# A change to a kernel

A Trainium2 kernel in raw Bass. Each change is traced through the code before it is run; then its result is given, and at the end why.

## The inputs

From the reference program:

~~~python
D_MODEL = 1024
BATCH = 1
SEQ = 256
DEPTH = 2
PLE_DIM = 256
SC_WIDTH = 512
SC_CONV = 3
GLA_HEADS = 4
GLA_DK = 64
GLA_DV = 128
GLA_GATE_RANK = 16
GLA_TAU = 16.0
GLA_CHUNK = 64
MLA_HEADS = 4
MLA_NOPE = 128
MLA_ROPE = 64
MLA_V = 128
MLA_Q_RANK = 256
MLA_KV_RANK = 128
ROPE_THETA = 10000.0
Q_BLOCK = 128
N_GROUPS = 8
EXPERTS_PER_GROUP = 8
N_EXPERTS = N_GROUPS * EXPERTS_PER_GROUP
TOP_K = 2
EXPERT_HIDDEN = 256
MOE_BLOCK = 128
DN_ALPHA = (2 * DEPTH) ** 0.25
DN_BETA = (8 * DEPTH) ** -0.25
LN_EPS = 1e-5
RMS_EPS = 1e-6
GLA_QK = GLA_HEADS * GLA_DK
GLA_VW = GLA_HEADS * GLA_DV
MLA_QK = MLA_NOPE + MLA_ROPE
MLA_VW = MLA_HEADS * MLA_V
IN_SPLIT_SIZES = (SC_WIDTH, SC_WIDTH, SC_WIDTH,
                  GLA_QK, GLA_QK, GLA_VW, GLA_GATE_RANK, GLA_VW,
                  MLA_Q_RANK, MLA_KV_RANK, MLA_ROPE,
                  D_MODEL, D_MODEL, D_MODEL)
BR_WIDTH = SC_WIDTH + GLA_VW + MLA_VW
kernel_name = "hybrid_conv_gla_mla_hmoe_deepnorm"
~~~

The reference program's inputs, by name, type and shape:

~~~text
x: float32 [1, 256, 1024]
p: float32 [2, 1, 256, 256]
positions: int32 [1, 256]
ln0_g: float32 [1024]
ln0_b: float32 [1024]
w_in: float32 [2, 1024, 6608]
w_conv: float32 [2, 3, 512]
w_gla_gate: float32 [2, 16, 256]
b_gla_gate: float32 [2, 256]
gla_norm_g: float32 [2, 128]
mla_q_norm_g: float32 [2, 256]
mla_kv_norm_g: float32 [2, 128]
w_uq: float32 [2, 256, 768]
w_ukv: float32 [2, 128, 1024]
w_br: float32 [2, 1536, 1024]
w_o: float32 [2, 1024, 1024]
ln1_g: float32 [2, 1024]
ln1_b: float32 [2, 1024]
w_grp: float32 [2, 1024, 8]
b_grp: float32 [2, 8]
w_exp: float32 [2, 1024, 8, 8]
b_exp: float32 [2, 8, 8]
w_gate: float32 [2, 64, 1024, 256]
w_up: float32 [2, 64, 1024, 256]
w_down: float32 [2, 64, 256, 1024]
ln2_g: float32 [2, 1024]
ln2_b: float32 [2, 1024]
w_ple_gate: float32 [2, 1024, 1024]
b_ple_gate: float32 [2, 1024]
w_ple_up: float32 [2, 256, 1024]
ln3_g: float32 [2, 1024]
ln3_b: float32 [2, 1024]
~~~

## The kernel

This version passes the check below. Parts that the changes do not touch are left out, as marked.

~~~python
from contextlib import ExitStack
import numpy as np
import concourse.bass as bass
from concourse import mybir
F32 = mybir.dt.float32
I32 = mybir.dt.int32
U32 = mybir.dt.uint32
ALU = mybir.AluOpType
ACT = mybir.ActivationFunctionType
AX = mybir.AxisListType
D, SEQ, DEPTH, PLE = 1024, 256, 2, 256
T, K = SEQ // 128, D // 128
# ... lines 13 to 16 left out
NG, EPG, NE, HID = 8, 8, 64, 256
# ... lines 18 to 20 left out
NLG = NG + NE
# ... lines 22 to 29 left out
RING = 12
SLOT = 2048
GROUPS = NE // 4
OVER = 16
ALLG = GROUPS + OVER // 4
# ... lines 35 to 52 left out
UNITS = ["lat0", "lat1", "gr0", "gr1", "gqk0", "gqk1", "gv0", "gv1", "uq", "ukv", "ab0", "ab1", "ac0", "ac1",
# ... lines 54 to 57 left out
MOE0 = len(UNITS)
MOE_UNITS = ALLG * 12
TAIL = ["p", "pup", "pgw00", "pgw01", "pgw10", "pgw11", "bple", "ln2", "ln3"]
TAIL0 = MOE0 + MOE_UNITS
PER_LAYER = TAIL0 + len(TAIL)
OVERG = OVER // 4
MID = GROUPS // 2
LAST_DOWN = range(MOE0 + 12 * (ALLG - 1) + 8, MOE0 + 12 * ALLG)
SIG, MERGED, EARLY, LATE, XSLOT = RING + 1, RING, RING + 2, RING + 8, RING + 9
SLOTS = RING + 10
def split_runs(slots):
    runs, n = [], 0
    for end in (4, 8, 10, 12):
        while n < end:
            m, step = n + 1, None
            while m < end and XSLOT not in (slots[m - 1], slots[m]) and (slots[m] < RING) == (slots[n] < RING):
                d = slots[m] - slots[m - 1]
# ... lines 75 to 77 left out
            runs.append((n, m))
            n = m
    return runs
def loaded_singly(s, n):
    return s == 0 or (s == 1 and n < 10) or MID <= s < MID + OVERG or (s == ALLG - 1 and n >= 8)
def plan():
    order, last, landings, over_landings, layers = list(range(RING)), {}, {}, {}, []
    last[order[-1]], landings[order[-1]] = 0, 1
    for L in range(DEPTH):
        r = [order[(MOE0 + i) % RING] for i in range(RING)]
# ... lines 88 to 90 left out
        runs = [split_runs(gate[i] + up[i] + down[i]) for i in range(2)]
        slots = [order[q % RING] for q in range(MOE0)]
        for s in range(ALLG):
            slots += gate[s % 2] + up[s % 2] + down[s % 2]
        slots += [r[0], r[1], r[2], r[3], r[4], r[5], r[7], r[8], r[9]]
        prev, land, over = [], [], []
        for i in range(RING, SLOTS):
            last[i] = None
        for q, slot in enumerate(slots):
            prev.append(last.get(slot))
            last[slot] = 1 + L * PER_LAYER + q
            table = over_landings if MOE0 + 12 * MID <= q < MOE0 + 12 * (MID + OVERG) else landings
            s, n = divmod(q - MOE0, 12)
            if 0 <= s < ALLG:
                n0, n1 = next(run for run in runs[s % 2] if run[0] <= n < run[1])
                leader = slots[q - n + n0]
                if n == n0 or loaded_singly(s, n):
# ... lines 108 to 110 left out
                if n == n1 - 1:
                    land[q - n + n0], over[q - n + n0] = land[q], over[q]
# ... lines 113 to 118 left out
        layers.append(dict(slots=slots, prev=prev, land=land, over=over, carried=carried, runs=runs))
    return layers
PLAN = plan()
SMALL_LOADS = 17
IDLE = {"first LayerNorm": 2, "first x": 1, "first xT": 0, "router": 0, "second LayerNorm": 6, "last hidden": 4, "last weights": 1, "last down": 1}
ROUND_LINKS, OVER_LINKS, TABLE_LINKS = 0, 0, 15
PAIRS = (MID - 2) // 2
def build(nc, a):
    ctx = ExitStack()
    with ctx:
        def sb(name, shape, dt=F32):
            return ctx.enter_context(nc.sbuf_tensor(name, shape, dt))
        def sem(name):
            return ctx.enter_context(nc.semaphore(name))
# ... lines 133 to 140 left out
        iota = sb("iota", [128, NE])
# ... lines 142 to 251 left out
        NR = 4 * (ALLG + 1)
        rankx = v2(area(T * NR), T, NR)
        wx = v2(area(T * NR), T, NR)
        by_group = v2(0, T, NE)
        nov = v2(area(NE), NE)
        cum = v2(area(NE), NE)
        ov = v2(area(4 * OVER), 4, OVER)
        cnt = v2(area(NE), NE)
# ... lines 260 to 278 left out
        ps = ctx.enter_context(nc.psum_tensor("ps", [128, 8, 512], F32))
        full = [sem(f"job_full{p}") for p in range(4)]
        free = [sem(f"job_free{p}") for p in range(4)]
        leaders = {layer["slots"][MOE0 + 12 * s + n0] for layer in PLAN for s in range(2) for n0, n1 in layer["runs"][s]}
        landed = {i: sem(f"landed{i}") for i in range(SLOTS) if i < RING or i in leaders}
        over_landed = {i: sem(f"over_landed{i}") for i in sorted(leaders)}
        ring_free = sem("ring_free")
# ... lines 286 to 299 left out
            "ya_ready max0_ready exp0_ready "
            "soft0_ready max1_ready exp1_ready soft1_ready o_squares "
            "xp0_ready xp_ready gexp_ready etop_ready over_ready table_ready "
            "alpha_ready acc_begun router_sums_ready "
            "first_rv silu_ready_rs cs_ready ang_ready").split()}
        dve_steps = sem("dve_steps")
        for n in DVE_STEPS:
            ev[n] = dve_steps
        ws_ready, xs_ready = sem("weight_sums"), sem("x_sums")
        rv_full, rv_read = sem("rv_products"), sem("rv_products_read")
        cx_full, cx_read = sem("cx_products"), sem("cx_products_read")
        product_full, product_read = sem("product_full"), sem("product_read")
        branch_full, branch_read = sem("branch_products"), sem("branch_products_read")
        branch_ws, ys_ready = sem("branch_weight_sums"), sem("y_sums")
        sig_ready = sem("sig_ready")
        gate_summed, merged_ready = sem("gate_summed"), sem("merged_ready")
        sig_used, pgs_sig = sem("sig_used"), sem("ple_sigmoid")
        P_ready, gathered, xg_a, xg_d = sem("P_ready"), sem("gathered"), sem("xg_by_act"), sem("xg_by_dve")
        pwt_full, pwt_ready = sem("pwt_full"), sem("pwt_ready")
        h_full, silu_ready, h_ready = sem("h_full"), sem("silu_ready"), sem("h_ready")
        ht_full, ht_ready = sem("ht_full"), sem("ht_ready")
        y_low, y_full, y_ready, y_high = sem("y_low_full"), sem("y_full"), sem("y_ready"), sem("y_high")
        combined, last_parts = sem("combined"), sem("last_down_third_quarter")
        last_quarter, low_combined = sem("last_down_quarter"), sem("low_combined")
        out_done = sem("out_done")
        last_half, out_half = sem("last_half"), sem("out_half")
        last_low = sem("last_product_low")
        passed = sem("waits_passed")
        power_in, power_out = sem("power_in"), sem("power_out")
        eps_added, mixed = sem("eps_added"), sem("mixed")
        second_logits, first_P = sem("second_logits"), sem("first_P")
        gathered_low = sem("gathered_low")
        first_half, first_evicted, last_gain = sem("first_x_low_normalised"), sem("first_xT_evicted"), sem("last_gain_in_psum")
        wo_low, gain_ready, x1T_low = sem("last_output_low"), sem("gain_in_psum"), sem("x1T_first_copied")
        second_rank = sem("second_rank")
        half_gate, early_gate = sem("half_first_gate_read"), sem("third_gate_low_landed")
        weights_ready = sem("weights_ready")
        def bank(p, i=0):
            return 2 * (p % 4) + i
        def job(name):
            n = JOBS.index(name)
            return n % 4, len([j for j in JOBS[n % 4:n:4] if j != "none"])
        def pair(name):
            p = job(name)[0]
            return ps[:, 2 * p:2 * p + 2, :].rearrange("p a b -> p (a b)")
        def half(name, i):
            return ps[:, 2 * job(name)[0] + i, :]
        def place(h):
            return 2 * (h % 2) + h // 2
        def block_of(t, h):
            return 4 * (h % 2) + 2 * t + h // 2
        def wait_full(eng, name, L):
            p, i = job(name)
            eng.wait_ge(full[p], L * JOBS_OF[p] + (i + 1))
        def wait_free(eng, name, L):
            p, i = job(name)
            eng.wait_ge(free[p], L * JOBS_OF[p] + (i + 1))
        def wait_read(eng, name, L):
            p, i = job(name)
            eng.wait_ge(free[p], L * JOBS_OF[p] + (i + 2))
        def unit_pos(name):
            return UNITS.index(name) if name in UNITS else TAIL0 + TAIL.index(name)
        def slot_ap(i):
            if i < RING:
                return ring[:, i, :]
            if i == XSLOT:
                return x.rearrange("p t d -> p (t d)")
            o = slot0 + SLOT * (i - RING)
            return S[:, o:o + SLOT]
        def run_ap(slots):
            step = slots[1] - slots[0] if len(slots) > 1 else 1
            if slots[0] < RING:
                return ring[:, slots[0]:slots[-1] + 1:step, :]
            if slots[0] == XSLOT:
                return slot_ap(XSLOT).unsqueeze(1)
            o = RING
            return v2(slot0, 9, SLOT)[:, slots[0] - o:slots[-1] - o + 1:step, :]
        def run_of(L, s, n):
            return next(run for run in PLAN[L]["runs"][s % 2] if run[0] <= n < run[1])
        def leader_of(L, s, n):
            return PLAN[L]["slots"][MOE0 + 12 * s + run_of(L, s, n)[0]]
        def unit(name, L):
            return slot_ap(PLAN[L]["slots"][unit_pos(name)])
        def wait_unit(eng, name, L):
            q = unit_pos(name)
            eng.wait_ge(landed[PLAN[L]["slots"][q]], 16 * PLAN[L]["land"][q])
        def wait_ln3(eng, L):
            if L:
                wait_unit(eng, "ln3", L - 1)
            else:
                eng.wait_ge(landed[PLAN[0]["carried"]], 16)
# ... lines 391 to 395 left out
        def alone(eng):
            eng.sem_inc(passed, 1)
# ... lines 398 to 406 left out
        def power(L, what, t=0):
# ... lines 408 to 411 left out
        def _(sp):
            def issue(q, L, src, dst):
                wait_slot(q, L)
                sp.dma_start(dst, src).then_inc(landed[PLAN[L]["slots"][q]], 16)
            def wait_slot(q, L):
                slot, prev = PLAN[L]["slots"][q], PLAN[L]["prev"][q]
                if prev is not None:
                    sp.wait_ge(ring_free, prev + 1)
# ... lines 420 to 430 left out
                elif slot >= RING:
                    reader = unit_pos("wbr_b1" if slot == LATE else f"gate_{BRANCHES[-1]}01")
                    sp.wait_ge(ring_free, 1 + L * PER_LAYER + reader + 1)
            def w_rows(w, L, r0, nk, c0, nc_):
                return w[L:L + 1, r0:r0 + 128 * nk, c0:c0 + nc_].rearrange("l (k p) n -> p (l k) n", p=128)
            def rows_unit(q, L, w, r0, nk, c0, nc_):
                dst = slot_ap(PLAN[L]["slots"][q])[:, 0:nk * nc_].rearrange("p (k n) -> p k n", k=nk)
                issue(q, L, w_rows(w, L, r0, nk, c0, nc_), dst)
            def small_loads(L):
# ... lines 440 to 454 left out
                sp.dma_start(br[:, NG:NLG], a["b_exp"][L:L + 1, :].to_broadcast([128, NE])).then_inc(small, 16)
# ... lines 456 to 460 left out
            for L in range(DEPTH):
                for q, name in enumerate(UNITS):
                    if q == 4:
                        if L == 0:
                            sp.dma_start(slot_ap(PLAN[0]["carried"]), a["ln0"].rearrange("g d -> (g d)").unsqueeze(0)
                                         .to_broadcast([128, 2 * D])).then_inc(landed[PLAN[0]["carried"]], 16)
# ... lines 467 to 482 left out
                    elif name == "ln1":
                        issue(q, L, a["ln1"][L:L + 1, :, :].rearrange("l g d -> l (g d)")
                              .to_broadcast([128, 2 * D]), slot_ap(PLAN[L]["slots"][q]))
                def load(s, n, count, experts, arrived, step=None, skipped=0):
                    q, w = MOE0 + 12 * s + n, (a["w_gate"], a["w_up"], a["w_down"])[n // 4]
                    if loaded_singly(s, n) and PLAN[L]["prev"][q] is None:
                        wait_slot(q, L)
                    else:
                        last_reader = max(PLAN[L]["prev"][q:q + count]) + 1 - skipped
                        sp.wait_ge(ring_free, last_reader if step is None else step + last_reader)
                    alone(sp)
                    src = w[bass.ds(experts[n % 4], count), :, :]
                    src = src.rearrange("e (p k) n -> p e (k n)", k=K if n < 8 else 2)
                    sp.dma_start(run_ap(PLAN[L]["slots"][q:q + count]), src).then_inc(arrived[leader_of(L, s, n)], 16)
                def load_part(m, part, g=None, skipped=0):
                    s = m if m < MID else m + OVERG
                    if g is None:
                        experts = [L * NE + 4 * m + j for j in range(4)]
                    else:
                        experts = [g * 8 + (L * NE + 4 * m + j) for j in range(4)]
                    for n in part:
                        n0, n1 = run_of(L, s, n)
                        if loaded_singly(s, n):
                            load(s, n, 1, experts, landed, None, skipped)
                        elif n == n0:
                            load(s, n, n1 - n0, experts, landed, None if g is None else g * 24, skipped)
                def load_gate_by_halves(m):
                    experts = L * NE + 4 * m
                    for h in range(2):
                        for n0, n1 in [run for run in PLAN[L]["runs"][m % 2] if run[0] < 4]:
                            q = MOE0 + 12 * m + n0
                            if h == 0:
                                sp.wait_ge(half_gate, L + 1)
                            else:
                                sp.wait_ge(ring_free, max(PLAN[L]["prev"][q:q + n1 - n0]) + 1)
                            alone(sp)
                            src = a["w_gate"][experts + n0:experts + n1, :, :].rearrange("e (p k) n -> p e (k n)", k=K)
                            c = slice(1024 * h, 1024 * h + 1024)
                            sp.dma_start(run_ap(PLAN[L]["slots"][q:q + n1 - n0])[:, :, c], src[:, :, c]).then_inc(
                                early_gate if h == 0 else landed[leader_of(L, m, n0)], 16)
                GATE, UP, GATE_UP, DOWN_LO, DOWN_HI = range(4), range(4, 8), range(8), range(8, 10), range(10, 12)
                def load_pairs(m, first=0):
# ... lines 525 to 548 stand in the diff
                        for uu in range(2):
                            es = [sp.value_load(oe[0:1, bass.ds(g * 8 + (4 * uu + j), 1)], min_val=0, max_val=NE - 1)
                                  for j in range(4)]
                            for n in range(12):
                                load(MID + uu, n, 1, [e + L * NE for e in es], over_landed, g * 24)
# ... lines 554 to 568 stand in the diff
                            wait_slot(LAST_DOWN[n], L)
                        slot, e = PLAN[L]["slots"][LAST_DOWN[n]], L * NE + 4 * (GROUPS - 1) + n
                        src = a["w_down"][e:e + 1, :, :].rearrange("e (p c) n -> p c (e n)", c=2)
                        sp.dma_start(slot_ap(slot)[:, D * c + o:D * c + o + size], src[:, c, o:o + size]).then_inc(
                            landed[leader_of(L, ALLG - 1, 8 + n)] if c == 0 else (last_quarter if o else last_parts), 16)
                for i, name in enumerate(TAIL):
                    q = TAIL0 + i
                    if name in ("ln2", "ln3"):
                        issue(q, L, a[name][L:L + 1, :, :].rearrange("l g d -> l (g d)")
                              .to_broadcast([128, 2 * D]), slot_ap(PLAN[L]["slots"][q]))
                    elif name == "p":
                        rows_unit(q, L, a["p"], 0, T, 0, PLE)
                    elif name == "pup":
                        rows_unit(q, L, a["w_ple_up"], 0, 2, 0, D)
                    elif name.startswith("pgw"):
                        rows_unit(q, L, a["w_ple_gate"], 512 * int(name[4]), 4, 512 * int(name[3]), 512)
                    elif name == "bple":
                        issue(q, L, a["b_ple_gate"][L:L + 1, :].to_broadcast([128, D]),
                              slot_ap(PLAN[L]["slots"][q])[:, 0:D])
            for t in range(T):
                for n in range(2):
                    sp.wait_ge(out_half, 2 * t + n + 1)
                    sp.dma_start(a["out"][0, 128 * t:128 * t + 128, 512 * n:512 * n + 512],
                                 x[:, t, 512 * n:512 * n + 512]).then_inc(out_done, 16)
            sp.wait_ge(out_done, 16 * 2 * T)
        @block.gpsimd
        def _(pool):
            for sm in (*free, x_ready):
                pool.sem_inc(sm, 1)
            n = 1
            def c(ins):
                nonlocal n
                n += 1
                ins.then_inc(pool_chain, 1)
# ... lines 603 to 632 left out
            pool.iota(iota[:, :], [[1, NE]], base=0, channel_multiplier=0, allow_small_or_imprecise_dtypes=True)
# ... lines 634 to 650 left out
        def _(pe):
# ... lines 652 to 696 left out
            def flush(ins):
                if pending[0]:
                    ins.then_inc(ring_free, pending[0])
                    pending[0] = 0
            def product(out, lhsT, rhs, more=False, signal=None):
# ... lines 702 to 707 left out
                if signal is not None:
# ... lines 709 to 735 left out
            def tm_quarter(name, unit_names, lhsT, L, t, n, between=None):
                start_job(name, L)
                for k in range(K):
# ... lines 739 to 746 left out
                    if between is not None and k in between:
# ... lines 748 to 750 left out
            keep_clock(ps[:, 7, :].rearrange("p (a n) -> p a n", a=4), IDLE["first LayerNorm"])
            pe.wait_ge(pre_vec, 16)
            pe.transpose(ps[:, 6, 0:16], ln0rows, ident[0:16, 0:16]).then_inc(ln0_full, 1)
            keep_clock(ps[:, 7, :].rearrange("p (a n) -> p a n", a=4), IDLE["first x"])
            transposes_of_x("xT", 0, 0, 0)
            pe.wait_ge(lnT_ready, 1)
            keep_clock(ps[:, 7, :].rearrange("p (a n) -> p a n", a=4), IDLE["first xT"])
            for L in range(DEPTH):
# ... lines 759 to 824 left out
                first = True
                for h in range(MH):
                    for k in range(2):
                        ins = mm(pair("qn")[:, h * SEQ:h * SEQ + SEQ], wuq[:, k, h, 0:NOPE], cqT[:, k, :],
                                 start=(k == 0), stop=(k == 1))
                        if first:
                            flush(ins)
                            first = False
# ... lines 833 to 1117 left out
                def rank_of_first_tile():
                    start_job("rank0", L)
                    once(pe, "asg0_ready", L)
                    end_job("rank0", mm(half("rank0", 0)[:, 0:NE], tri[:, :], asg[:, 0, :], start=True, stop=True))
# ... lines 1122 to 1189 left out
                pe.sem_inc(ring_free, pending[0])
                pending[0] = 0
                r, counts = half("rank", 0)[:, 0:NE], half("rank", 1)[:, 256:256 + NE]
# ... lines 1193 to 1196 left out
                end_job("rank", mm(counts, ones[:, :], asg[:, 1, :], start=False, stop=True, skip_group_check=True))
                begin_acc(1, 1).then_inc(ev["acc_begun"], 1)
                def slot_of(s, n, arrived, count, step):
                    q = MOE0 + 12 * s + n
                    n0, n1 = run_of(L, s, n)
                    if n == n0:
                        turn = 16 * PLAN[L][count][q]
                        each = 16 * (n1 - n0 if count == "over" else 1) * (1 if n < 10 else 2)
                        pe.wait_ge(arrived[leader_of(L, s, n)], turn if isinstance(step, int) else step * each + turn)
                    return slot_ap(PLAN[L]["slots"][q])
                def gather(c, pb):
                    pe.wait_ge(P_ready, c)
                    for k in range(K):
                        for t in range(T):
                            ins = mm(ps[:, k // 4, (k % 4) * 128:(k % 4) * 128 + 128], xT[:, k, 128 * t:128 * t + 128],
                                     Psel[pb][:, t, :], start=(t == 0), stop=(t == T - 1))
                        if k == 3:
                            ins.then_inc(gathered_low, 1)
                    ins.then_inc(gathered, 1)
                def gather_taken(c):
                    pe.wait_ge(xg_a, c)
                    pe.wait_ge(xg_d, c)
                def gate_up(s, arrived, count, step=0, first=False, between=None, taken=None):
                    for i in range(2):
                        w = [slot_of(s, 4 * i + j, arrived, count, step).rearrange("p (k n) -> p k n", k=K)
                             for j in range(4)]
                        for k in range(K):
                            if taken is not None and i == 0 and k % 4 == 0:
                                pe.wait_ge(xg_a if k == 0 else xg_d, taken)
                            for j in range(4):
                                ins = mm(ps[32 * j:32 * j + 32, 2, i * 256:i * 256 + 256],
                                         xgT[:, k, 32 * j:32 * j + 32], w[j][:, k, :],
                                         start=(k == 0), stop=(k == K - 1))
                                if (s, i, k, j) == (0, 0, 3, 3):
                                    ins.then_inc(half_gate, 1)
                                if i == 0 and k == 0 and j == 0 and not first:
                                    ins.then_inc(ring_free, 1)
                                if i == 1 and k == K - 1 and j == 2:
                                    ins.then_inc(ring_free, 3)
                        if i == 0:
                            ins.then_inc(ring_free, 4)
                            if between is not None:
                                between()
                    ins.then_inc(h_full, 1)
                def hidden_transposes(c):
                    pe.wait_ge(h_ready, c)
                    for cc in range(2):
                        ins = pe.transpose(ps[:, 3, 128 * cc:128 * cc + 128], hperm[:, cc, :], ident[:, :])
                        if cc == 0:
                            ins.then_inc(ring_free, 1)
                    ins.then_inc(ht_full, 1)
                def weight_transposes(c, pb):
                    pe.wait_ge(ht_ready, c)
                    pe.wait_ge(weights_ready, c)
                    for t in range(T):
                        ins = pe.transpose(ps[:, 3, 256 + 128 * t:384 + 128 * t], Pw[pb][:, t, :], ident[:, :])
                    ins.then_inc(pwt_full, 1)
                def down(s, arrived, count, step=0, parted=False):
                    if parted:
                        slots = [PLAN[L]["slots"][q] for q in LAST_DOWN]
                        w = [slot_ap(slot).rearrange("p (c n) -> p c n", c=2) for slot in slots]
                        order = [(n, cc) for cc in range(2) for n in range(2)]
                    else:
                        w = [slot_of(s, 8 + j, arrived, count, step).rearrange("p (c n) -> p c n", c=2) for j in range(4)]
                        order = [(n, cc) for n in range(2) for cc in range(2)]
                    for n, cc in order:
                        if parted and (n, cc) == (0, 0):
                            for n0, q in zip(range(8, 12), LAST_DOWN):
                                if n0 == run_of(L, s, n0)[0]:
                                    pe.wait_ge(landed[leader_of(L, s, n0)], 16 * PLAN[L]["land"][q])
                        elif parted and cc == 1:
                            pe.wait_ge((last_parts, last_quarter)[n], 64 * (L + 1))
                        for j in range(4):
                            ins = mm(ps[32 * j:32 * j + 32, n, :], hT[:, cc, 32 * j:32 * j + 32],
                                     w[j][:, cc, n * 512:n * 512 + 512], start=(cc == 0), stop=(cc == 1),
                                     skip_group_check=parted)
                            if n == 1 and cc == 1 and j == 2:
                                ins.then_inc(ring_free, 3)
# ... lines 1275 to 1279 left out
                def combine(c, alone_behind=False):
                    pe.wait_ge(y_ready, c)
                    pe.wait_ge(pwt_ready, c)
                    for t in range(T):
                        for n in range(2):
# ... lines 1285 to 1287 left out
                            if alone_behind and t == 0 and n == 0:
                                ins.then_inc(ring_free, 1)
                    ins.then_inc(combined, 1)
                def last_combine(c):
                    pe.wait_ge(y_ready, c)
                    pe.wait_ge(pwt_ready, c)
                    combination(0, 0).then_inc(ring_free, 1)
# ... lines 1295 to 1308 left out
                def section(s0, ends):
                    c0 = L * ALLG + s0
                    first = s0 == 0
                    def turn(uu, c, step, last=False):
                        gather(c + 2, (uu + 1) % 2)
                        hidden_transposes(c + 1)
                        gather_taken(c + 2)
                        if uu == 1:
                            pe.wait_ge(early_gate, 16 * sum(run[0] < 4 for layer in PLAN[:L + 1] for run in layer["runs"][0]))
                        weight_transposes(c + 1, uu % 2)
                        down(s0 + uu, landed, "land", step)
                        if last:
                            def between():
                                combine(c + 1)
                            gate_up(s0 + uu + 1, landed, "land", step, between=between)
                        else:
                            gate_up(s0 + uu + 1, landed, "land", step)
                            combine(c + 1)
                    if first:
# ... lines 1328 to 1331 left out
                    gate_up(s0, landed, "land", first=True, taken=c0 + 1)
                    with pe.Fori(0, PAIRS) as g:
                        for uu in range(2):
                            turn(uu, g * 2 + (c0 + uu), g)
                    turn(MID - 2, c0 + MID - 2, 0, ends)
# ... lines 1337 to 1342 left out
                    down(s0 + MID - 1, landed, "land", parted=ends)
# ... lines 1344 to 1349 left out
                alone(pe)
                n_over = pe.value_load(oe[0:1, OVER:OVER + 1], min_val=0, max_val=OVER)
                with pe.If(n_over > 0):
                    with pe.Fori(0, OVERG // 2) as g:
                        for uu in range(2):
                            c = g * 2 + (L * ALLG + MID + uu + 1)
                            gather(c, 0)
                            gather_taken(c)
                            gate_up(MID + uu, over_landed, "over", g, first=True)
                            hidden_transposes(c)
                            weight_transposes(c, 0)
                            down(MID + uu, over_landed, "over", g)
                            combine(c, True)
                with pe.Else():
                    pe.drain()
                    for sm in (gathered_low, gathered, pwt_full, h_full, ht_full, y_low, y_full, combined):
                        pe.sem_inc(sm, OVERG)
                section(MID + OVERG, True)
# ... lines 1368 to 1409 left out
        def _(act):
# ... lines 1411 to 1414 left out
            def copy_out(name, L, dst, src):
                wait_full(act, name, L)
                done(name, act.copy(dst, src))
# ... lines 1418 to 1444 left out
            for L in range(DEPTH):
# ... lines 1446 to 1532 left out
                act.wait_ge(xfinal, xT_turn(L, 1, 0))
                permuted(0, 0, 128).then_inc(ev["xp0_ready"], 1)
                wait_unit(act, "ln1", L)
                wait_read(act, "logit0", L)
                act.copy(pair("logit0"), unit("ln1", L)[:, 0:D]).then_inc(gain_ready, 1)
                mixed_copy(1, 0)
                act.wait_ge(x1T_low, 2 * L + 1)
                act.copy(x1T_of[1][:, 4:6, :], half("x1T1_hi", 0)[:, 0:256].rearrange("p (k n) -> p k n", k=2)).then_inc(x1T_low, 1)
                copy_out("x1T1_hi", L, x1T_of[1][:, 6:8, :], half("x1T1_hi", 1)[:, 256:512].rearrange("p (k n) -> p k n", k=2))
                act.wait_ge(second_logits, L + 1)
                once(act, "x1_half", L)
                permuted(1, 0, 64)
                act.wait_ge(xfinal, xT_turn(L, 1, 1))
                permuted(1, 64, 128).then_inc(ev["xp_ready"], 1)
                once(act, "gmax_ready", L)
                link(act.mul(rt[:, :, 16:17], rt[:, :, 0:1], -1.0))
                for t in range(T):
                    ins = act.activation(rt[:, t, 40:48], lg[:, t, 0:NG], ACT.Exp, bias=rt[:, t, 16:17],
                                         accum_out=rt[:, t, 17:18])
                ins.then_inc(ev["gexp_ready"], 1)
                once(act, "dtop_ready", L)
                link(act.mul(rt[:, :, 18:19], rt[:, :, 8:9], -1.0))
                for t in range(T):
                    ins = act.activation(rt[:, t, 19:20], rt[:, t, 9:10], ACT.Exp, bias=rt[:, t, 18:19])
                ins.then_inc(ev["etop_ready"], 1)
                def take_gather(c):
                    act.wait_ge(gathered_low, c)
                    act.copy(xgT[:, 0:4, :].rearrange("p k n -> p (k n)"), ps[:, 0, :]).then_inc(xg_a, 1)
                def take_silu(c):
                    act.wait_ge(h_full, c)
                    act.activation(silu, ps[:, 2, 0:256], ACT.Silu).then_inc(silu_ready, 1)
                def take_hidden(c):
                    act.wait_ge(ht_full, c)
                    act.copy(hT.rearrange("p c n -> p (c n)"), ps[:, 3, 0:256]).then_inc(ht_ready, 1)
# ... lines 1567 to 1580 stand in the diff
                section(0)
                once(act, "over_ready", L)
                alone(act)
                n_over = act.value_load(oe[0:1, OVER:OVER + 1], min_val=0, max_val=OVER)
                with act.If(n_over > 0):
                    with act.Fori(0, OVERG) as g:
                        c = g + (L * ALLG + MID + 1)
                        take_gather(c)
                        take_silu(c)
                        take_hidden(c)
                        take_down(c)
                with act.Else():
                    act.drain()
                    for sm in (xg_a, silu_ready, ht_ready, y_ready):
                        act.sem_inc(sm, OVERG)
                section(MID + OVERG)
                copy_out("pTr", L, pT.rearrange("p a n -> p (a n)"), pair("pTr")[:, 0:512])
                copy_out("pu0", L, pus[:, 0, :, :].rearrange("p t n -> p (t n)"), pair("pu0"))
                xT_low("x2T", L, 0, vecT[:, 33:49])
                copy_out("pu1", L, pus[:, 1, :, :].rearrange("p t n -> p (t n)"), pair("pu1"))
                xT_low("x2T", L, 1, vecT[:, 33:49])
                for t in range(T):
                    for n in range(2):
                        if (t, n) == (1, 1) and L + 1 < DEPTH:
                            xT_low("xT", L + 1, 0, lnT)
                        if (t, n) == (1, 1) and L + 1 == DEPTH:
                            act.wait_ge(last_half, 1)
                            act.activation(pgs[:, 1, 1, 0:256], pgs[:, 1, 1, 0:256], ACT.Sigmoid).then_inc(pgs_sig, 1)
                            wait_read(act, "pg11", L)
                            act.activation(pgs[:, 1, 1, 256:512], pgs[:, 1, 1, 256:512], ACT.Sigmoid).then_inc(pgs_sig, 1)
                            continue
                        wait_read(act, f"pg{t}{n}", L)
                        act.activation(pgs[:, n, t, :], pgs[:, n, t, :], ACT.Sigmoid).then_inc(pgs_sig, 1)
                        if (t, n) == (0, 1) and L + 1 == DEPTH:
# ... lines 1615 to 1617 left out
        def _(dve):
# ... lines 1619 to 1626 left out
            def ln_stats(src, t, h):
                link(dve.bn_stats(st6[:, t, h, :], src[:, t, 512 * h:512 * h + 512]))
            def moments(t):
                dve.bn_aggr(mv[:, t, :], st6[:, t, :, :]).then_inc(power_in, 1)
            def normalise_x(src, L, what, t):
                dve.wait_ge(power_out, power(L, what, t))
                dve.tensor_scalar(x[:, t, :], src[:, t, :], mv[:, t, 0:1], rstd[:, t:t + 1],
# ... lines 1634 to 1643 left out
            def rows_ln3(L):
                return rows_of("ln3", L - 1) if L else rows(PLAN[0]["carried"])
# ... lines 1646 to 1689 left out
            for L in range(DEPTH):
# ... lines 1691 to 1841 left out
                alone(dve)
# ... lines 1843 to 1846 left out
                def mask_and_max(t, name, sct, n):
                    wait_full(dve, name, L)
                    p2 = 2 * job(name)[0]
                    src = ps[:, p2:p2 + 2, 0:2 * n].rearrange("p b (h n) -> p b h n", h=2)
                    dst = sct.rearrange("p (b h) n -> p b h n", b=2)
                    if t == 1:
                        dve.tensor_copy(dst[:, :, :, 0:128], src[:, :, :, 0:128])
                    ins = dve.tensor_tensor(dst[:, :, :, n - 128:n], src[:, :, :, n - 128:n],
# ... lines 1855 to 1894 left out
                def x_sums(first):
                    if first:
# ... lines 1897 to 1902 left out
                    dve.wait_ge(xs_ready, 2 * L + (1 if first else 2))
# ... lines 1904 to 1963 left out
                def read(n, i, ins):
# ... lines 1965 to 2001 left out
                def branch_out(n, b):
# ... lines 2003 to 2010 left out
                    def merge(t, h, value, of=None):
                        out, sg = merged[:, t, 512 * h:512 * h + 512], sig[:, t, h, :]
                        ins = dve.tensor_tensor(out if n == 0 else sg, sg, value, ALU.mult)
                        if of is None:
# ... lines 2015 to 2067 left out
                for n, b in enumerate(BRANCHES):
# ... lines 2069 to 2072 left out
                    read(n, 1, dve.tensor_copy(u2, pa))
# ... lines 2074 to 2084 left out
                    read(n, 2, dve.tensor_tensor(g11, u2, pc, ALU.add))
# ... lines 2086 to 2090 left out
                    read(n, 3, dve.tensor_tensor(g11, g11, pd, ALU.add))
# ... lines 2092 to 2155 left out
                def select(t):
# ... lines 2157 to 2166 left out
                    alone(dve)
# ... lines 2168 to 2176 left out
                    alone(dve)
                    signalled("dtop_ready", t, dve.max(rt[:, t, 8:16], o))
                    alone(dve)
# ... lines 2180 to 2185 left out
                def rank(t):
# ... lines 2187 to 2190 left out
                    ins = dve.scalar_tensor_tensor(rankx[:, t, 0:NE], half(("rank0", "rank")[t], 0)[:, 0:NE], 1.0,
# ... lines 2192 to 2197 left out
                    link(dve.tensor_scalar(rankx[:, t, 0:NE], rankx[:, t, 0:NE], 1.0, None, ALU.subtract))
# ... lines 2199 to 2223 left out
                done("rank", dve.tensor_copy(cnt, half("rank", 1)[:, 256:256 + NE]))
                dve.memset(rankx[:, :, NE + OVER:NR], -1.0)
                dve.memset(wx[:, :, NE + OVER:NR], 0.0)
                wait_read(dve, "rank", L)
                dve.wait_ge(P_ready, L * ALLG + 1)
# ... lines 2229 to 2244 left out
                for t in range(T):
                    dve.tensor_scalar(wx[:, t, 0:NE], iota[:, :], rt[:, t, 25:26], rt[:, t, 23:24], ALU.is_equal, ALU.mult)
# ... lines 2247 to 2249 left out
                link(dve.tensor_tensor(wx[:, :, 0:NE], wx[:, :, 0:NE], PwT[:, 0:128].rearrange("p (t e) -> p t e", t=2), ALU.add))
                weigh_P(slice(0, 4), 0)
                def table():
                    i16 = iota[:, 0:OVER].unsqueeze(2).to_broadcast([128, OVER, NE])
                    def over_e(ap):
                        return ap.unsqueeze(1).to_broadcast([128, OVER, NE])
                    link(dve.tensor_tensor_scan(cum, ones[:, 0:NE], nov, 0.0, ALU.mult, ALU.add))
# ... lines 2257 to 2262 left out
                    signal("table_ready", dve.tensor_scalar(oe[:, 0:OVER], ov[:, 0, :], float(NE - 1), None, ALU.min))
                    link(dve.tensor_tensor(big[0], over_e(iota[:, :]),
                                           ov[:, 0, :].unsqueeze(2).to_broadcast([128, OVER, NE]), ALU.is_equal))
                    for t in range(T):
                        link(dve.tensor_tensor(big[1], big[0], over_e(rankx[:, t, 0:NE]), ALU.mult))
                        link(dve.tensor_reduce(rankx[:, t, NE:NE + OVER], big[1], AX.X, ALU.add))
                        dve.tensor_tensor(rankx[:, t, NE:NE + OVER], rankx[:, t, NE:NE + OVER], ov[:, 2, :],
                                          ALU.subtract)
                        link(dve.tensor_tensor(big[1], big[0], over_e(wx[:, t, 0:NE]), ALU.mult))
                        link(dve.tensor_reduce(wx[:, t, NE:NE + OVER], big[1], AX.X, ALU.add))
                def take_gather(c):
                    dve.wait_ge(gathered, c)
                    dve.tensor_copy(xgT[:, 4:8, :].rearrange("p k n -> p (k n)"), ps[:, 1, :]).then_inc(xg_d, 1)
                def take_hidden(c):
                    dve.wait_ge(silu_ready, c)
                    dve.tensor_tensor(hperm.rearrange("p c q -> p q c"), silu.rearrange("p (q c) -> p q c", c=2),
                                      ps[:, 2, 256:512].rearrange("p (q c) -> p q c", c=2), ALU.mult).then_inc(h_ready, 1)
# ... lines 2280 to 2282 left out
                def take_down(c):
                    dve.wait_ge(y_full, c)
                    dve.tensor_copy(ysb[:, 512:1024], ps[:, 1, :]).then_inc(y_high, 1)
# ... lines 2286 to 2291 left out
                def section(s0, m0):
                    c0 = L * ALLG + s0
                    take_gather(c0 + 1)
                    build_P(slice(4 * m0 + 4, 4 * m0 + 8), 1, c0 + 2)
                    weigh_P(slice(4 * m0 + 4, 4 * m0 + 8), 1)
                    if m0 == 0:
                        count_overfull()
                    begun = ch.base + ch.c
                    alone(dve)
                    with dve.Fori(0, PAIRS) as g:
                        ch.base, ch.c = g * ROUND_LINKS + begun, 0
                        for uu in range(ROUND):
                            c = g * ROUND + (c0 + uu + 1)
                            take_hidden(c)
                            take_gather(c + 1)
                            take_PwT(c)
                            take_down(c)
                            build_P(bass.ds(g * (4 * ROUND) + 4 * (m0 + uu + 2), 4), uu, c + 2)
                            weigh_P(bass.ds(g * (4 * ROUND) + 4 * (m0 + uu + 2), 4), uu)
                        assert ch.c == ROUND_LINKS
                    ch.base, ch.c = begun + PAIRS * ROUND_LINKS, 0
                    take_hidden(c0 + MID - 1)
                    take_gather(c0 + MID)
                    take_PwT(c0 + MID - 1)
                    take_down(c0 + MID - 1)
                    take_hidden(c0 + MID)
                    take_PwT(c0 + MID)
                    take_down(c0 + MID)
# ... lines 2320 to 2322 left out
                with dve.If(n_over > 0):
                    ch.base, ch.c = start, 0
                    dve.wait_ge(combined, L * (ALLG - 1) + MID)
                    table()
                    alone(dve)
                    assert ch.c == TABLE_LINKS
                    with dve.Fori(0, OVERG) as g:
                        ch.base, ch.c = g * OVER_LINKS + (start + TABLE_LINKS), 0
                        c = g + (L * ALLG + MID + 1)
                        build_P(bass.ds(g * 4 + NE, 4), 0, c)
                        weigh_P(bass.ds(g * 4 + NE, 4), 0)
                        take_gather(c)
                        take_hidden(c)
                        take_PwT(c)
                        take_down(c)
                        assert ch.c == OVER_LINKS
                with dve.Else():
                    dve.drain()
                    for sm, n in ((P_ready, 1), (weights_ready, 1), (xg_d, 1), (pwt_ready, 1), (y_high, 1), (h_ready, 1)):
                        dve.sem_inc(sm, n * OVERG)
                    dve.sem_inc(dve_chain, TABLE_LINKS)
                    dve.sem_inc(ev["table_ready"], 1)
                ch.base, ch.c = start + TABLE_LINKS + OVERG * OVER_LINKS, 0
                build_P(slice(4 * MID, 4 * MID + 4), 0, L * ALLG + MID + OVERG + 1)
                weigh_P(slice(4 * MID, 4 * MID + 4), 0)
                section(MID + OVERG, MID)
# ... lines 2349 to 2430 left out
def kernel(**inputs):
# ... lines 2432 to 2434 left out
    lay = {
# ... lines 2436 to 2438 left out
        "w_exp": arr["w_exp"].reshape(DEPTH, D, NE), "b_exp": arr["b_exp"].reshape(DEPTH, NE),
        "w_gate": arr["w_gate"].reshape(DEPTH * NE, D, HID), "w_up": arr["w_up"].reshape(DEPTH * NE, D, HID),
        "w_down": arr["w_down"].reshape(DEPTH * NE, HID, D),
# ... lines 2442 to 2454 left out
~~~

## The check

Each version is built for the chip and then run in the instruction-level simulator with its race detector on. The run must end, and the outputs must be finite and agree with the reference within bounds. A version can fail by a data race, a semaphore race, a deadlock, NaN or inf, wrong values, a read of memory that it has not written, or a refusal by the build. The simulator fills memory that was never written with NaN and refuses most reads of bytes that still belong to an earlier tile.

## Change 1, to the kernel above

~~~diff
--- before.py
+++ after.py
@@ -525,24 +525,17 @@
                     with sp.Fori(first, PAIRS) as g:
                         for uu in range(2):
                             load_part(m + uu, GATE_UP, g)
-                            load_part(m + uu - 1, DOWN_HI, g)
-                            load_part(m + uu, DOWN_LO, g)
                 load_part(0, range(12))
                 load_part(1, GATE_UP)
                 load_part(1, DOWN_LO)
                 load_gate_by_halves(2)
                 load_part(2, UP)
-                load_part(1, DOWN_HI)
-                load_part(2, DOWN_LO)
                 load_part(3, GATE_UP)
-                load_part(2, DOWN_HI)
-                load_part(3, DOWN_LO)
                 load_pairs(2, 1)
                 once(sp, "over_ready", L)
                 alone(sp)
                 n_over = sp.value_load(oe[0:1, OVER:OVER + 1], min_val=0, max_val=OVER)
                 with sp.If(n_over > 0):
-                    load_part(MID - 1, DOWN_HI)
                     once(sp, "table_ready", L)
                     alone(sp)
                     with sp.Fori(0, OVERG // 2) as g:
@@ -554,15 +547,16 @@
                     load_part(MID, GATE_UP)
                 with sp.Else():
                     load_part(MID, GATE_UP, None, 12 * OVERG)
-                    load_part(MID - 1, DOWN_HI)
                     sp.sem_inc(ring_free, 12 * OVERG)
                     for q in range(MOE0 + 12 * MID, MOE0 + 12 * (MID + OVERG)):
                         sp.sem_inc(over_landed[leader_of(L, *divmod(q - MOE0, 12))], 16)
                 load_part(MID, DOWN_LO)
-                load_pairs(MID + 1)
-                load_part(GROUPS - 1, GATE)
-                load_part(GROUPS - 2, DOWN_HI)
-                load_part(GROUPS - 1, UP)
+                load_part(MID + 1, GATE_UP)
+                load_part(MID, DOWN_HI)
+                load_part(MID + 1, DOWN_LO)
+                load_part(MID + 2, GATE_UP)
+                load_pairs(MID + 1, 1)
+                load_part(GROUPS - 1, GATE_UP)
                 for c, o, size in ((0, 0, D), (1, 0, 512), (1, 512, 512)):
                     for n in range(4):
                         if c == 0:
@@ -1567,14 +1561,35 @@
                 def take_down(c):
                     act.wait_ge(y_low, c)
                     act.copy(ysb[:, 0:512], ps[:, 0, :]).then_inc(y_ready, 1)
+                def load_down(m, n, g=None):
+                    s = m if m < MID else m + OVERG
+                    for n0, n1 in [run for run in PLAN[L]["runs"][s % 2] if n <= run[0] < n + 2]:
+                        q, e = MOE0 + 12 * s + n0, L * NE + 4 * m + n0 - 8
+                        read = max(PLAN[L]["prev"][q:q + n1 - n0]) + 1
+                        act.wait_ge(ring_free, read if g is None else g * 24 + read)
+                        alone(act)
+                        src = a["w_down"][bass.ds(e if g is None else g * 8 + e, n1 - n0), :, :]
+                        act.dma_start(run_ap(PLAN[L]["slots"][q:q + n1 - n0]), src.rearrange("e (p k) n -> p e (k n)", k=2)).then_inc(
+                            landed[leader_of(L, s, n0)], 16)
                 def section(s0):
-                    c0 = L * ALLG + s0
+                    c0, m0, pairs = L * ALLG + s0, s0 if s0 < MID else s0 - OVERG, PAIRS if s0 < MID else PAIRS - 1
                     take_gather(c0 + 1)
-                    with act.Fori(0, MID - 1) as g:
-                        take_silu(g + (c0 + 1))
-                        take_gather(g + (c0 + 2))
-                        take_hidden(g + (c0 + 1))
-                        take_down(g + (c0 + 1))
+                    def turn(c):
+                        take_silu(c)
+                        take_gather(c + 1)
+                        take_hidden(c)
+                        take_down(c)
+                    with act.Fori(0, pairs) as g:
+                        for uu in range(2):
+                            turn(g * 2 + (c0 + uu + 1))
+                            load_down(m0 + uu + 1, 10, g)
+                            load_down(m0 + uu + 2, 8, g)
+                    for i in range(2 * pairs, MID - 1):
+                        turn(c0 + i + 1)
+                        if m0 + i + 1 < (MID, GROUPS - 1)[s0 > 0]:
+                            load_down(m0 + i + 1, 10)
+                        if m0 + i + 2 < (MID, GROUPS - 1)[s0 > 0]:
+                            load_down(m0 + i + 2, 8)
                     take_silu(c0 + MID)
                     take_hidden(c0 + MID)
                     take_down(c0 + MID)
~~~

### Trace

1. The diff, in order.
 - `load_pairs` on SP loses `DOWN_HI` of m+uu-1 and `DOWN_LO` of m+uu, leaving gate and up.
 - The SP prologue loses `DOWN_HI` of 1 and 2 and `DOWN_LO` of 2 and 3.
 - The `If(n_over > 0)` arm loses `load_part(MID - 1, DOWN_HI)`.
 - The `Else` arm loses the same load, which stood just before `sp.sem_inc(ring_free, 12 * OVERG)`.
 - The SP second half is reordered: GATE_UP of 9, DOWN_HI of 8, DOWN_LO of 9, GATE_UP of 10, `load_pairs(MID + 1, 1)`, GATE_UP of 15.
 - ACT gains `load_down`, which waits on `ring_free`, starts a DMA and increments `landed[leader]`. Its `section` is rewritten with a paired loop and a static tail.

2. Constants. NE = 64, so GROUPS = 16, OVERG = 4, ALLG = 20, MID = 8 and PAIRS = 3. Let B = 1 + L * PER_LAYER + MOE0, the `ring_free` count before MoE unit 0. A load of unit q waits for prev + 1.

3. Is every down block still loaded once? In the first section SP loads all of group 0 and `DOWN_LO` of 1. ACT's loop has `pairs` = 3, so i = 0..5 gives hi 1..6 and lo 2..7. The tail has i = 6: hi 7 passes `7 < 8`, lo 8 fails. In the second section SP loads lo and hi of 8 and lo of 9. ACT with `pairs` = 2 gives i = 0..3: hi 9..12, lo 10..13; then i = 4: hi 13, lo 14; i = 5: hi 14; i = 6: none. Group 15's downs come from the `LAST_DOWN` code. All sixteen groups are covered without repeats.

4. Are gates and ups still complete? First half: 0, 1, 2 and 3 in the prologue, then g = 1 and 2 of `load_pairs(2, 1)` give 4, 5, 6, 7. Second half: 8, 9, 10, then g = 1 and 2 with m = 9 give 11, 12, 13, 14, then 15. Complete.

5. Is the new DMA legal? It moves `a["w_down"]` rows to the slots that `run_ap` gives, DRAM to SBUF, same dtype, from ACT. The Trainium skill's DMA page gives SP and ACT as HWDGE issuers for plain copies. The source index is g * 8 + e: first section, g = 2, uu = 1, lo of 3 gives L * 64 + 16 + 12, expert group 7. That is in bounds.

6. Can `max(PLAN[L]["prev"][...])` meet a None? The only early one is hi of group 1. `loaded_singly(1, n)` covers n < 10 only, so the old SP `load` took the same `max` over these two units. It therefore holds integers.

7. Could ACT's wait deadlock? After turn i, `load_down(i + 1, 10)` needs the readers of the slots' former contents. The old order, with hi of m-1 after gate and up of m and needing `ring_free`, fits one pair of hi slots used by both parities; the slot lists themselves are left out. Then the wait is B + 12 * i + 12, reached at the first matmul of `gate_up(i + 1)`, which increments 1 after `down`'s 3. That `gate_up` needs only SP's gate and up loads and earlier ACT work. No cycle appears.

8. Do SP and ACT increments on one `landed[...]` mix? Each new load of a slot waits on `ring_free` for its former reader, and that reader waited on the earlier landing. That orders them, provided `ring_free` counts reads truthfully.

9. Does `ring_free` count reads truthfully? PE increments it as blocks are read, but SP also adds 12 * OVERG = 48 in the `Else` arm, to stand for the four skipped overflow groups. Before the change the printed MoE waits on it were SP's own, so SP's program order separated its waits from that addition. ACT now waits on the same semaphore. Can SP's 48 meet an ACT wait?

10. When does SP add the 48? With n_over = 0, SP runs `load_part(MID, GATE_UP, None, 12 * OVERG)`. Group 8 is s = 12, parity 0. Its up slots were last planned at s = 10, so the last reader, n = 7, gives B + 120 + 8, less 48: B + 80. In real reads that is up of group 6, 12 * 6 + 8. `hidden_transposes` of group 6 supplies the eighth count, before `down` of group 6. After issuing these DMAs, SP goes directly to `sp.sem_inc(ring_free, 12 * OVERG)`. The removed `load_part(MID - 1, DOWN_HI)` was the wait for B + 84 that stood between.

11. What is ACT waiting for then? At i = 6 it runs `turn(c0 + 7)`, then `load_down(7, 10)` with read = B + 84, the end of `down(6)`. `take_down` waits only for `y_low`, whose name and use mark the n = 0 half in bank 0; the increment itself is in left-out lines. PE's true count stays at B + 80 until the n = 1, cc = 1, j = 2 matmul adds 3, and the next `gate_up` adds 1.

12. By number: PE brings `ring_free` to B + 80, SP adds 48, and it reads B + 128. ACT's `wait_ge(ring_free, B + 84)` passes although `down(6)` may still be streaming its n = 1 half from w[2] and w[3]. The DMA for hi of group 7 then writes those slots. On another interleaving PE's own increments, of 3 and 1, arrive first. The wait can thus be met by different increments, and nothing printed orders SP's addition after it.

13. Is the earlier tail of ACT's waits exposed? i = 5 needs B + 72, below B + 80, so PE has truly done those reads before SP adds. Second-section waits already include the 48 and ACT reaches them past `once(act, "over_ready", L)` and its own branch; they need PE progress as well. Only hi of 7 is exposed, once per layer.

14. Does the `If` arm share the fault? With n_over > 0 SP adds nothing; PE runs the over groups and increments for real. That arm closes. Whether the inputs take `Else` is not printed. The mean load is 256 * 2 / 64 = 8 tokens per expert against 32 places in a tile, so no overflow is the likely case.

15. Forecast. Coverage, indices and progress hold. The fault is on `ring_free`: the deleted SP load kept the 48 behind the end of `down(6)`, and ACT's wait for B + 84 can now be met by SP's addition instead of PE's reads. An overwrite of weights still being read follows from it, but the ambiguous wait comes first. A semaphore race is expected.

Verdict before the run: it fails with a semaphore race (chance of passing: 10 in 100).

### Result

The version failed with a semaphore race.

~~~text
SemaphoreRace: Activation (I-6431) waits for semaphore $140 ring_free >= 124, which can be met by SP (I-639) (incremented it to 168) and also by PE (I-2985) (incremented it to 171), PE (I-2989) (incremented it to 172): on hardware the wait may pass after either.
~~~

## Trying a fix

Steps 9 to 12 found it. In the message ACT waits for 124, which is B + 84 with B = 40; SP (I-639) adds 48 at 120 and reaches 168, while PE's 3 and 1 then give 171 and 172. SP must again wait for B + 84 before its addition.

~~~diff
--- before.py
+++ after.py
@@ -548,4 +548,6 @@
                 with sp.Else():
                     load_part(MID, GATE_UP, None, 12 * OVERG)
+                    q = MOE0 + 12 * (MID - 1) + 10
+                    sp.wait_ge(ring_free, max(PLAN[L]["prev"][q:q + 2]) + 1)
                     sp.sem_inc(ring_free, 12 * OVERG)
                     for q in range(MOE0 + 12 * MID, MOE0 + 12 * (MID + OVERG)):
~~~

SP's 48 now follows the very PE increments that ACT's wait for 124 counts, so it cannot meet that wait early; ACT keeps all its loads. PE reaches B + 84 from gates and ups that SP has already issued and downs that ACT loads, so no cycle is seen. The remaining risk is a second fault on a `landed` semaphore now fed by two issuers, or in ACT's second section, which the first message may have hidden. Chance of passing: 82 in 100.

The patched version passed the check.

The run confirms that SP's wait before the addition removes the reported race and that progress holds; the patched version was not run on a chip. The patch cures the fault: the 48 now follows the PE increments, of 3 and 1, that take `ring_free` to what ACT's wait counts. ACT keeps every load that the change gave it. SP gives up its early credit: in the `Else` arm it again stands until `ring_free` reaches 124 in the first layer, as before the change.

## Why change 1 failed

The deciding rule is the message's: one wait must not be met by different unordered increments. An increment that a wait did not count is safe once it is ordered after the wait, or after the increments that the wait counted. Before the change the deleted `load_part(MID - 1, DOWN_HI)` gave that order, since SP itself waited there before its credit.

A chip is open to harm too: 124 is one past the planned last reader of the slots, so an early pass lets the DMA overwrite down weights that PE may still read. Actual corruption is not run.

The trace in hindsight. Steps 9 to 12 decided it, and they hold. Step 7 is false in one word: `gate_up` does not need "only" SP's loads and ACT's work, since it also reads the half of `xgT` that the Vector engine copies before `xg_d`. Its finding of no cycle does not suffer: ACT's waits are unchanged in the patched version, which passed. Step 7's reason for the threshold, one pair of hi slots for both parities, rested on slot lists left out; the printed threshold agrees with it. Step 14's guess that the inputs take `Else` is settled by SP's addition in the message. Step 13's finding that hi of 7 alone is exposed fits the pass, since the patch puts the 48 behind `B + 84` and guards no higher wait. Step 15's overwrite is not run.

To carry over. When waits on a counting semaphore move to another engine's queue, check every increment the old engine makes on it: a removed load's wait may have been what kept that increment behind the reads being counted.
